# A change to a kernel

A Trainium2 kernel in raw Bass. Each change is traced through the code before it is run; then its result is given, and at the end why.

## The inputs

From the reference program:

~~~python
D_MODEL = 1024
BATCH = 1
SEQ = 256
DEPTH = 2
N_A_LAYERS = DEPTH // 2
N_B_LAYERS = DEPTH - N_A_LAYERS
CONV_WIDTH = 3
FFN_HIDDEN = -(-8 * D_MODEL // (3 * 256)) * 256
N_HEADS = 16
N_KV_GROUPS = 4
HEADS_PER_GROUP = N_HEADS // N_KV_GROUPS
HEAD_DIM = 64
L_CMP = 32
D_CMP = 16
L_SLC = 64
N_SEL = 16
WINDOW = 512
CMP_HIDDEN = 256
Q_BLOCK = 64
N_KV_SETS = 6
RMS_EPS = 1e-5
NEG_INF = -1e30
FORCE_BONUS = 1e4
DEPTH_2 = 1
ATTN_WIDTH = D_MODEL // 2
ATTN_HEAD_DIM = 64
N_ATTN_HEADS = ATTN_WIDTH // ATTN_HEAD_DIM
MLSTM_WIDTH = D_MODEL - ATTN_WIDTH
N_MLSTM_HEADS = 4
MLSTM_HEAD_DIM = MLSTM_WIDTH // N_MLSTM_HEADS
MLSTM_CHUNK = 64
CONV_WIDTH_2 = 4
DILATED_PATTERNS = ((128, 1), (512, 4), (2048, 16))
ATTN_BLOCK = 128
ATTN_SCALE = ATTN_HEAD_DIM ** -0.5
D_FF = ((8 * D_MODEL // 3 + 255) // 256) * 256
N_MOD = 6
RMS_EPS_2 = 1e-6
IN_COLS = sum(IN_SPLITS)
_drawn_inputs = setup_inputs
def setup_inputs(seed=0):
    out = dict(first_inputs(seed))
    for name, value in second_inputs(seed + 1).items():
        if name != "x":
            out[name + "_2"] = value
    return out
def setup_inputs(seed=0):
    import zlib
    import numpy as np
    out = dict(_drawn_inputs(seed))
    spreads = {}
    factors = {'kv_norm': 7.14,
     'cmp_pe_k': 8.0,
     'cmp_pe_v': 8.0,
     'b_norm': 8.0,
     'f_norm': 2.959,
     'g_mix_2': 4.337,
     'b_conv_2': 64.0,
     'b_igate_2': 200.0,
     'q_norm_g_2': 8.0,
     'k_norm_g_2': 8.0,
     'mlstm_norm_g_2': 19.65,
     'g_ffn_2': 4.078}
    for name, (base, spread) in spreads.items():
        noise = np.random.default_rng([zlib.crc32(name.encode()), seed]).standard_normal(out[name].shape)
        drawn = base * np.exp(spread * noise) if base else spread * noise
        out[name] = __import__('jax').numpy.asarray(drawn.astype(out[name].dtype))
    for name, factor in factors.items():
        out[name] = (out[name] * factor).astype(out[name].dtype)
    return out
~~~

## The kernel

This version passes the check below. Parts that the changes do not touch are left out, as marked.

~~~python
from contextlib import ExitStack
import concourse.bass as bass
from concourse import mybir
F32 = mybir.dt.float32
F32R = mybir.dt.float32r
ALU = mybir.AluOpType
ACT = mybir.ActivationFunctionType
AX_X = mybir.AxisListType.X
P = 128
T = 256
TT = T // P
D = 1024
KT = D // P
FFN = 2816
FT = FFN // P
NH, NG = 16, 4
HD = 64
NH2 = 8
NM = 4
# ... lines 20 to 30 left out
CV, BG, AO = 0, 8, 12
# ... lines 32 to 36 left out
MX = F1 + FT
MO = MX + 14
F2 = MO + 4
GTOTAL = F2 + FT
FFNS = (F0, F1, F2)
MX_COLS = (0, 2, 1, 3, 4, 6, 5, 7, 10, 8, 11, 9, 12, 13)
# ... lines 43 to 64 left out
CHUNKS, CHUNK_OF = plan_chunks()
def layer_kernel(nc, t, out, last_stage=7):
    ctx = ExitStack()
    def sb(name, shape, dt=F32, on=ctx):
        return on.enter_context(nc.sbuf_tensor(name, shape, dt))
    def sem(name):
        return ctx.enter_context(nc.semaphore(name))
    g_raw = sb("g_raw", [P, 2, KT, 512])
    g_hi = sb("g_hi", [P, 2, KT, 256], F32R)
    g_lo = sb("g_lo", [P, 2, KT, 256], F32R)
    xres = sb("xres", [P, KT, T])
    opa_hi = sb("opa_hi", [P, KT, T], F32R)
    opa_lo = sb("opa_lo", [P, KT, T], F32R)
# ... lines 78 to 87 left out
    csil = sb("csil", [P, KT])
# ... lines 89 to 92 left out
    qg_raw = sb("qg_raw", [P, KT, 48], on=over_q)
    qg_hi = sb("qg_hi", [P, KT, 48], F32R, on=over_q)
    qg_lo = sb("qg_lo", [P, KT, 48], F32R, on=over_q)
    over_q.close()
    over_q = ExitStack()
    gain_sq = sb("gain_sq", [P, KT, P], on=over_q)
# ... lines 99 to 113 stand in the diff
    lstm_mask = sb("lstm_mask", [P, 384])
    sel4 = sb("sel4", [NM, NM, P])
    small = sb("small", [P, 64])
    cfac = sb("cfac", [P, TT, NH])
    over = ExitStack()
    ada_acc = sb("ada_acc", [P, 6 * D], on=over)
    ada_raw = sb("ada_raw", [P, 2, 2, 512], on=over)
    over.close()
    over = ExitStack()
    qk_a = sb("qk_a", [P, KT, T], on=over)
    v_a = sb("v_a", [P, TT, 512], on=over)
    qk_m = sb("qk_m", [P, KT, T], on=over)
# ... lines 126 to 133 stand in the diff
    opb_lo = sb("opb_lo", [P, KT, T], F32R, on=over_b)
    d_raw = sb("d_raw", [P, 2, 2, D], on=over_b)
    d_hi = sb("d_hi", [P, 2, D], F32R, on=over_b)
    d_lo = sb("d_lo", [P, 2, D], F32R, on=over_b)
    over_b.close()
    over_b = ExitStack()
# ... lines 140 to 163 left out
    rows = sb("rows", [NM, 7, T], on=over_b)
# ... lines 165 to 169 left out
    l_sq = sb("l_sq", [P, NM, T], on=over_b)
    l_out = sb("l_out", [P, NM, T], on=over_b)
    mix = sb("mix", [P, NM, T], on=over_b)
# ... lines 173 to 180 stand in the diff
    stored = sem("stored")
    consts = sem("consts")
    g_hi_made, g_lo_made = sem("g_hi_made"), sem("g_lo_made")
    d_hi_made, d_lo_made = sem("d_hi_made"), sem("d_lo_made")
    side_hi, side_lo = sem("side_hi"), sem("side_lo")
    g_done, g_evac = sem("g_done"), sem("g_evac")
    d_done, tail_done = sem("d_done"), sem("tail_done")
    opa_hi_made, opa_made = sem("opa_hi_made"), sem("opa_made")
    opb_hi_made, opb_made = sem("opb_hi_made"), sem("opb_made")
    csil_made = sem("csil_made")
    ada_added, ada_summed, mod_made = sem("ada_added"), sem("ada_summed"), sem("mod_made")
# ... lines 192 to 216 left out
    ls_done, ls_made, num_done, lsq_made = sem("ls_done"), sem("ls_made"), sem("num_done"), sem("lsq_made")
    den_done, den_sq, lss_done, lms_made = sem("den_done"), sem("den_sq"), sem("lss_done"), sem("lms_made")
# ... lines 219 to 225 stand in the diff
        return ap.rearrange("p k (two n) -> p k two n", two=2)
    def pair(bank, n=T):
# ... lines 228 to 230 left out
    def gbank(g):
        return 4 + g % 4
# ... lines 233 to 236 left out
    def par_col(name, i=0, n=1):
        return par[:, ROWS[name] + i:ROWS[name] + i + n]
    def raw_step(g):
        c = CHUNK_OF[g]
        return raw_cols(c % 2, g % 2, CHUNKS[c][0] == "pair")
    def raw_cols(slot, half, paired):
        if paired:
            return halves(g_raw[:, slot, :, :])[:, :, :, half * P:(half + 1) * P]
        return g_raw[:, slot, :, half * 256:(half + 1) * 256]
    def part_view(parts, g, paired):
        return halves(parts[:, g % 2, :, :]) if paired else parts[:, g % 2, :, :]
# ... lines 248 to 267 left out
    PT_NSA = 3 * NH // 2
    def c4(ap):
        return ap.rearrange("p (x n) -> p x n", n=16)
    A_FILL = {"n0": 0, "n1": 1, "n2": 2, "attn": 3, "n5": 4, "mix": 5, "n6": 6}
# ... lines 272 to 278 stand in the diff
            eng.wait_ge(res_added, {2: 0, 4: 4, 5: 8, 7: 12}[n] + j + 1)
    Y_BASE = {5: 0, 6: 8}
    glimit = {1: F0, 2: KV, 3: F1, 4: MX, 5: MO, 6: F2, 7: GTOTAL}[last_stage]
    climit = CHUNK_OF[glimit - 1] + 1
    def released(eng, c):
# ... lines 284 to 286 left out
        if kind == "cmp":
            eng.wait_ge(cmp_hid_done, g + 1)
        else:
            eng.wait_ge(g_hi_made, g + 2)
            eng.wait_ge(g_lo_made, g + 2)
# ... lines 292 to 295 left out
        for first, n, w in ((BG, 4, t["a_w_in"][0]), (AO, 4, t["a_w_out"][0]), (KV, 6, t["w_kv"]),
                            (QG, 4, t["b_w_qg"][0]), (WO, 4, t["b_w_o"][0]),
                            (MX, 14, t["w_in_2"][0]), (MO, 4, t["w_out_2"][0])):
# ... lines 299 to 308 left out
    def by_tile(w):
        return w.rearrange("(k p) n -> p k n", p=P)
    block = ctx.enter_context(nc.Block())
    @block.sync
    def _(sp):
# ... lines 314 to 317 left out
        def load_g(c):
# ... lines 319 to 326 left out
            wa, wb, ca, cb = weight_of(g)
# ... lines 328 to 330 left out
            if MX <= g < MO:
                for i in range(2):
                    col = 256 * MX_COLS[g - MX + i]
# ... lines 334 to 339 left out
        def load_d(f, c, slot):
            src = down_weight(f).rearrange("(c j p) n -> p c j n", j=2, p=P)
            sp.dma_start(d_raw[:, slot:slot + 1, :, :], src[:, bass.ds(c, 1), :, :]).then_inc(d_loaded[slot], 16)
        def load_ffn(f):
            c0, g0, d0, dc0 = CHUNK_OF[FFNS[f]], FFNS[f], FT * f, FT // 2 * f
            for c in range(3):
                load_g(c0 + c)
                if c == 0 and f > 0:
                    sp.wait_ge(g_done, (WO if f == 1 else MO) + 1)
                if dc0 + c >= 2:
                    sp.wait_ge(d_hi_made, 2 * (dc0 + c - 1))
                    sp.wait_ge(d_lo_made, 2 * (dc0 + c - 1))
                load_d(f, c, (dc0 + c) % 2)
            wa, wb = ffn_weights(f)
            with sp.Fori(0, 4) as i:
                for r in range(2):
                    sp.wait_ge(g_hi_made, i * 4 + (g0 + 4 + 2 * r))
                    sp.wait_ge(g_lo_made, i * 4 + (g0 + 4 + 2 * r))
                    load_pair((c0 + 3 + r) % 2, wa, wb, i * 512 + 256 * (3 + r), i * 512 + 256 * (3 + r))
                    sp.wait_ge(d_hi_made, i * 4 + (d0 + 4 + 2 * r))
                    sp.wait_ge(d_lo_made, i * 4 + (d0 + 4 + 2 * r))
                    load_d(f, i * 2 + (3 + r), (dc0 + 3 + r) % 2)
# ... lines 362 to 373 stand in the diff
            if g in FFNS:
                load_ffn(FFNS.index(g))
                c += FT // 2
            else:
# ... lines 378 to 381 left out
                if g == KV + 4:
                    sp.wait_ge(d_done, FT)
                    for w in range(2):
                        sp.dma_start(w2_k[:, :, w, :], t["cmp_w2_k"].rearrange("(a p) n -> p a n", p=P)).then_inc(w2_loaded, 16)
                    sp.dma_start(w2_v[:, :, :], t["cmp_w2_v"].rearrange("(a p) n -> p a n", p=P)).then_inc(w2_loaded, 16)
        for j in range(4):
            piece_ready(sp, last_stage, j)
            sp.dma_start(out[:, 2 * j:2 * j + 2, :], xres[:, 2 * j:2 * j + 2, :]).then_inc(stored, 16)
        sp.wait_ge(stored, 64)
    @block.gpsimd
    def _(pool):
        made = [0]
        def const(ins):
            made[0] += 1
            ins.then_inc(consts, 1)
            pool.wait_ge(consts, made[0])
        const(pool.memset(ident[:, :], 0.0))
        const(pool.affine_select(out=ident[:, :], in_=ident[:, :], compare_op=ALU.not_equal, fill=1.0,
                                 base=0, pattern=[[-1, P]], channel_multiplier=1))
# ... lines 401 to 406 left out
        def load_ada(first, last):
            for m in range(first, last):
                n, k = m // 4, m % 4 * 2
                if m >= 2:
                    pool.wait_ge(ada_added, 2 * (m - 1))
                pool.dma_start(ada_raw[:, m % 2, :, :],
                               w_ada[:, k:k + 2, n * 512:(n + 1) * 512]).then_inc(ada_loaded[m % 2], 16)
# ... lines 414 to 416 left out
        for a, lo, w in ((1, 0, 256), (0, 256, 128)):
# ... lines 418 to 423 left out
        const(pool.iota(cd, pattern=[[-P, TT], [16, 16]], base=0, channel_multiplier=-1,
                        allow_small_or_imprecise_dtypes=True))
        const(pool.tensor_scalar(cd, cd, 15.5, None, ALU.add))
        const(pool.affine_select(out=cd, in_=cd, compare_op=ALU.is_ge, fill=NEG, base=-31,
                                 pattern=[[P, TT], [-16, 16]], channel_multiplier=1))
# ... lines 429 to 432 left out
        const(pool.affine_select(out=any_vis[:, 0:1], in_=any_vis[:, 0:1], compare_op=ALU.is_ge, fill=0.0,
                                 base=-31, pattern=[[0, 1]], channel_multiplier=1))
        const(pool.memset(blk16, 1.0))
        const(pool.affine_select(out=blk16, in_=blk16, compare_op=ALU.is_ge, fill=0.0, base=0,
                                 pattern=[[-16, 8]], channel_multiplier=1))
        const(pool.affine_select(out=blk16, in_=blk16, compare_op=ALU.is_ge, fill=0.0, base=15,
                                 pattern=[[16, 8]], channel_multiplier=-1))
        const(pool.memset(lstm_mask[:, :], 0.0))
        for lo, w in ((0, 256), (256, 128)):
# ... lines 442 to 451 stand in the diff
            for h in range(NH):
                if h >= 2:
                    pool.wait_ge(shifted, h - 1)
                pool.tensor_scalar(bias_h[:, h % 2, :], dist[:, :], SLOPES[h], None, ALU.mult).then_inc(bias_made, 1)
        if last_stage >= 5:
            for k in range(KT):
# ... lines 458 to 471 stand in the diff
                                     pattern=[[1, 256]], channel_multiplier=-1))
            pool.wait_ge(comb_done, 2)
            const(pool.tensor_tensor(dil_count[:, :], dil_count[:, :], dil_mask[:, :], ALU.add))
# ... lines 475 to 478 left out
            const(pool.tensor_scalar(dil_mask[:, :], dil_count[:, :], 0.5, NEG, ALU.is_lt, ALU.mult))
            assert made[0] == c_dil
    @block.scalar
    def _(act):
        def split_g(g):
# ... lines 484 to 493 stand in the diff
            act.activation(part_view(g_hi, g, paired), raw_step(g), ACT.Copy).then_inc(g_hi_made, 1)
        def gained_hi(n, j, buf, signal, gain, first=0):
            piece_ready(act, n, j)
            for k in (2 * j, 2 * j + 1):
                act.activation(buf[:, k, :], xres[:, k, :], ACT.Identity, scale=par_col(gain, first + k)).then_inc(signal, 1)
        def squares(n, j):
            piece_ready(act, n, j)
            act.activation(ybuf[:, 2 * j:2 * j + 2, :], xres[:, 2 * j:2 * j + 2, :], ACT.Square).then_inc(sq_made, 1)
# ... lines 502 to 505 left out
        def product_and_gained(first, n, buf, signal, gain, gain_first):
            for s in range(5):
                if s < 4:
                    act.wait_ge(g_done, first + s + 1)
# ... lines 510 to 530 left out
        def ffn(f):
            g0, d0, c0, dc0 = FFNS[f], FT * f, CHUNK_OF[FFNS[f]], FT // 2 * f
            def step(i, r, tail=False, first=False, ahead=False):
                s4 = i * 4
                g = gu[:, r % 2, 0, :]
                if f < 2:
                    act.wait_ge(gu_made, s4 + (d0 + r + 1))
                    act.activation(g, g, ACT.Silu).then_inc(silu_made, 1)
                else:
                    act.wait_ge(g_done, s4 + (g0 + r + 1))
                    act.activation(g, ps[:, gbank(g0 + r), 0:T], ACT.Silu).then_inc(silu_made, 1)
                if not tail and not ahead:
                    c = c0 + (r + 2) // 2
                    act.wait_ge(g_loaded[c % 2], i * 32 + 32 * (c // 2 + 1))
                    act.wait_ge(g_done, s4 + (g0 + r + 1))
                    act.activation(part_view(g_hi, g0 + r, True), raw_cols(c % 2, r % 2, True),
                                   ACT.Copy).then_inc(g_hi_made, 1)
                act.wait_ge(hid_made, s4 + (d0 + r + 1))
                if not first or d0 + r >= 2:
                    act.wait_ge(d_done, s4 + (d0 + r - 1))
                act.activation(hid_hi[:, r % 2, :], gu[:, r % 2, 1, :], ACT.Copy).then_inc(hid_hi_made, 1)
                c = dc0 + r // 2
                free = None if first and d0 + r < 2 else s4 + (d0 + r - 1)
                split_d(r % 2, c % 2, i * 16 + 16 * (c // 2 + 1), free, r % 2)
                if tail:
                    split_g(g0 + 20 + r + 2)
# ... lines 557 to 595 stand in the diff
            act.activation(opb_hi[:, 2 * s:2 * s + 2, :], ybuf[:, 2 * s:2 * s + 2, :], ACT.Copy).then_inc(opb_hi_made, 1)
        product_and_gained(AO, 1, opa_hi, opa_hi_made, "f_norm", 0)
# ... lines 598 to 831 left out
    def _(dve):
# ... lines 833 to 837 left out
        def split_g(g):
            if g >= glimit:
                return
            paired = CHUNKS[CHUNK_OF[g]][0] == "pair"
            dve.wait_ge(g_hi_made, g + 1)
            dve.tensor_tensor(part_view(g_lo, g, paired), raw_step(g), part_view(g_hi, g, paired).bitcast(F32),
                              ALU.subtract).then_inc(g_lo_made, 1)
        def add_squares(n, pieces=(1, 2, 3)):
            for j in pieces:
                dve.wait_ge(sq_made, 4 * norm_index(n) + j + 1)
                ins = dve.tensor_tensor(ybuf[:, 0:2, :], ybuf[:, 0:2, :], ybuf[:, 2 * j:2 * j + 2, :], ALU.add)
# ... lines 849 to 852 left out
        def norm_parts(scale, fills):
            for hi, lo, hi_signal, hi0, lo_signal, gain, bias in fills:
# ... lines 855 to 859 left out
                for k in range(KT):
# ... lines 861 to 864 left out
                    if bias is None:
                        ins = dve.tensor_tensor(lo[:, k, :], ybuf[:, k, :], h, ALU.subtract)
                    else:
                        ins = dve.scalar_tensor_tensor(out=lo[:, k, :], in0=ybuf[:, k, :], scalar=mod_col(bias + k),
                                                       in1=h, op0=ALU.add, op1=ALU.subtract)
                    ins.then_inc(lo_signal, 1)
        def gained_lo(j, hi, lo, hi_signal, hi0, lo_signal, gain, first=0):
            for k in (2 * j, 2 * j + 1):
                dve.wait_ge(hi_signal, hi0 + k + 1)
                dve.scalar_tensor_tensor(out=lo[:, k, :], in0=xres[:, k, :], scalar=par_col(gain, first + k),
                                         in1=hi[:, k, :].bitcast(F32), op0=ALU.mult,
                                         op1=ALU.subtract).then_inc(lo_signal, 1)
# ... lines 877 to 881 left out
        def split_d(dslot, slot, n, j):
            dve.wait_ge(d_hi_made, n)
            dve.tensor_tensor(d_lo[:, dslot, :], d_raw[:, slot, j, :], d_hi[:, dslot, :].bitcast(F32),
                              ALU.subtract).then_inc(d_lo_made, 1)
        def ada_pair(f, i, q):
            m0 = 24 * f + q
            dve.wait_ge(ada_loaded[q % 2], i * 32 + 16 * (m0 // 2 + 1))
            acc = ada_acc[:, bass.ds(i * 512 + 3072 * f, 512)]
            for half in range(2):
                k, raw = 2 * q + half, ada_raw[:, q % 2, half, :]
                if k == 0:
                    ins = dve.tensor_scalar(acc, raw, csil[:, 0:1], None, ALU.mult)
                else:
                    dve.wait_ge(ada_added, i * 8 + 48 * f + k)
                    ins = dve.scalar_tensor_tensor(out=acc, in0=raw, scalar=csil[:, k:k + 1], in1=acc,
# ... lines 897 to 903 stand in the diff
                                     in1=par_col("g_ffn_2" if half else "g_mix_2", 0, 8),
                                     op0=ALU.add, op1=ALU.mult).then_inc(mod_made, 1)
        def ffn(f, norm, fill=None, gain=None, bias=None, follow=None):
            g0, d0, c0, dc0 = FFNS[f], FT * f, CHUNK_OF[FFNS[f]], FT // 2 * f
            def step(i, r, tail=False, ahead=False):
                s4 = i * 4
                g, u = gu[:, r % 2, 0, :], gu[:, r % 2, 1, :]
                if f < 2:
                    dve.wait_ge(g_done, s4 + (g0 + r + 1))
                    dve.tensor_tensor(gu[:, r % 2, :, :], pair(gbank(g0 + r)),
                                      rstd[:, :].unsqueeze(1).to_broadcast([P, 2, T]), ALU.mult).then_inc(gu_made, 1)
                    dve.wait_ge(gu_made, s4 + (d0 + r + 1))
                    dve.wait_ge(silu_made, s4 + (d0 + r + 1))
                    dve.tensor_tensor(u, g, u, ALU.mult).then_inc(hid_made, 1)
                else:
                    dve.wait_ge(silu_made, s4 + (d0 + r + 1))
                    dve.tensor_tensor(u, g, ps[:, gbank(g0 + r), T:2 * T], ALU.mult).then_inc(hid_made, 1)
                if not tail and not ahead:
                    c = c0 + (r + 2) // 2
                    dve.wait_ge(g_hi_made, s4 + (g0 + r + 3))
                    dve.tensor_tensor(part_view(g_lo, g0 + r, True), raw_cols(c % 2, r % 2, True),
                                      part_view(g_hi, g0 + r, True).bitcast(F32), ALU.subtract).then_inc(g_lo_made, 1)
                dve.wait_ge(hid_hi_made, s4 + (d0 + r + 1))
                dve.tensor_tensor(hid_lo[:, r % 2, :], u, hid_hi[:, r % 2, :].bitcast(F32),
                                  ALU.subtract).then_inc(hid_lo_made, 1)
                c = dc0 + r // 2
# ... lines 930 to 937 stand in the diff
                invert_rms(norm)
            else:
# ... lines 940 to 942 left out
            if f == 0:
                dve.wait_ge(csil_made, 1)
            if f == 1:
                dve.wait_ge(mod_made, 1)
# ... lines 947 to 953 stand in the diff
            for r in range(2):
                step(5, r, tail=True)
            for j in range(4):
# ... lines 957 to 966 left out
                for k in (2 * j, 2 * j + 1):
                    ins = dve.scalar_tensor_tensor(out=xres[:, k, :], in0=pair(j)[:, k % 2, :], scalar=mod_col(40 + k),
                                                   in1=xres[:, k, :], op0=ALU.mult, op1=ALU.add)
                ins.then_inc(res_added, 1)
            if follow:
                follow(3)
        def evac(ins, g):
# ... lines 974 to 987 stand in the diff
            z, u = zpad[:, i % 2, :], ybuf[:, i, :]
            evac(dve.tensor_tensor(z[:, 4:T + 4], ps[:, gbank(g), T:2 * T], gu[:, i % 2, 0, :], ALU.mult), g)
            own(dve.tensor_tensor(z[:, 4:T + 4], z[:, 4:T + 4], r_sq, ALU.mult))
            own(dve.tensor_scalar(u, z[:, 2:T + 2], par_col("a_conv", i), None, ALU.mult))
# ... lines 992 to 1010 stand in the diff
                if s < 4:
                    dve.wait_ge(g_done, first + s + 1)
                    x = xres[:, 2 * s:2 * s + 2, :]
                    evac(dve.tensor_tensor(x, pair(gbank(first + s)), x, ALU.add), first + s)
# ... lines 1015 to 1025 left out
        if last_stage >= 3:
# ... lines 1027 to 1040 left out
            for s in range(6):
# ... lines 1042 to 1066 left out
                if s == 0:
                    dve.wait_ge(kv_copied, 1)
# ... lines 1069 to 1074 stand in the diff
                evac(dve.scalar_tensor_tensor(out=q_t[:, 2 * s:2 * s + 2, :], in0=pair(gbank(g)), scalar=HD ** -0.5,
                                              in1=r_both, op0=ALU.mult, op1=ALU.mult), g)
# ... lines 1077 to 1088 left out
            dve.wait_ge(consts, c_block1)
# ... lines 1090 to 1137 left out
            for j in range(NH // 2 + 2):
# ... lines 1139 to 1143 left out
                if j >= 2:
                    dve.wait_ge(opa_hi_made, 8 * A_FILL["attn"] + j - 1)
                    dve.tensor_tensor(opa_lo[:, j - 2, :], ps[:, 7, 0:T],
                                      opa_hi[:, j - 2, :].bitcast(F32), ALU.subtract).then_inc(opa_made, 1)
# ... lines 1148 to 1150 left out
        if last_stage >= 5:
            total = gu[:, 1, :, :]
            for j in range(1, 4):
                dve.wait_ge(sq_made, 4 * 4 + j + 1)
                ins = dve.tensor_tensor(total, ybuf[:, 0:2, :] if j == 1 else total, ybuf[:, 2 * j:2 * j + 2, :], ALU.add)
                if j < 3:
                    own(ins)
                else:
                    ins.then_inc(sq_added, 1)
# ... lines 1160 to 1162 left out
            dve.scalar_tensor_tensor(out=r_next, in0=rstd[:, :], scalar=1e-6 * D, in1=ps[:, 0, T:2 * T],
                                     op0=ALU.mult, op1=ALU.add).then_inc(ms_made, 1)
# ... lines 1165 to 1171 stand in the diff
                evac(dve.tensor_copy(qk_a[:, 2 * b:2 * b + 2, :], pair(gbank(g))), g)
            def scale_residual(s):
                for k in (2 * s, 2 * s + 1):
                    ins = dve.scalar_tensor_tensor(out=xres[:, k, :], in0=xres[:, k, :],
                                                   scalar=par_col("final_norm", k), in1=rstd[:, :],
                                                   op0=ALU.mult, op1=ALU.mult)
                ins.then_inc(res_added, 1)
            def scale_heads(s):
                dve.wait_ge(qk_root, s + (3 if s < 2 else 5))
                for k in (2 * MX_COLS[s], 2 * MX_COLS[s] + 1):
                    ins = dve.scalar_tensor_tensor(out=qk_a[:, k, :], in0=qk_a[:, k, :],
                                                   scalar=q_gain if k < 4 else par_col("k_norm_g_2"),
                                                   in1=ybuf[:, k, :], op0=ALU.mult, op1=ALU.mult)
                ins.then_inc(qk_made, 1)
# ... lines 1186 to 1222 left out
            def conv(n):
                for w in (1, 2, 3):
                    for a in range(2):
# ... lines 1226 to 1230 left out
                        ins = dve.scalar_tensor_tensor(out=qk_m[:, i, :], in0=zpad[:, a, 1 + w:T + 1 + w],
                                                       scalar=par_col("w_conv_2", 8 * w + i), in1=qk_m[:, i, :],
                                                       op0=ALU.mult, op1=ALU.add)
                        if w < 3:
                            links[0] += 1
                            ins.then_inc(dve_own, 1)
                ins.then_inc(conv_made, 1)
# ... lines 1238 to 1248 left out
            own(dve.reciprocal(rstd[:, :], rstd[:, :]))
            split_g(MX + 2)
# ... lines 1251 to 1273 stand in the diff
            split_g(MX + 8)
            dve.wait_ge(a_turned, 1)
            dve.wait_ge(emt_made, 1)
            dve.tensor_copy(a_col[:, :, :], ps[:, 2, 256:264].rearrange("p (a n) -> p a n", a=TT)).then_inc(a_made, 1)
# ... lines 1278 to 1299 left out
        if last_stage >= 6:
# ... lines 1301 to 1332 left out
            for s in range(4):
                dve.wait_ge(g_done, MO + s + 1)
                for a in range(2):
                    k = 2 * s + a
                    ins = dve.scalar_tensor_tensor(out=xres[:, k, :], in0=pair(gbank(MO + s))[:, a, :],
# ... lines 1338 to 1347 left out
    def _(pe):
        def g_step(g, hi, lo, ready, tokens_out=False, waited=False, ks=range(KT), first_half=None):
            slot = g % 2
            b = gbank(g)
            if not waited and ks[0] == 0:
                pe.wait_ge(g_hi_made, g + 1)
                pe.wait_ge(g_lo_made, g + 1)
                if g >= 4:
                    g_free(g - 4)
            for k in ks:
                ready(k)
                if first_half is not None:
                    hi, lo = first_half if k < 4 else (opa_hi, opa_lo)
                for a in range(2):
                    for n, (w, x) in enumerate(((g_hi, hi), (g_hi, lo), (g_lo, hi))):
                        wt, xt = w[:, slot, k, :], x[:, k, :]
                        st = dict(start=(k == 0 and a == 0 and n == 0), stop=(k == KT - 1 and n == 2),
                                  skip_group_check=True)
                        if tokens_out:
                            mm = pe.matmul(pair(b)[:, a, :], xt[:, a * P:(a + 1) * P], wt, **st)
                        else:
                            mm = pe.matmul(pair(b)[:, a, :], wt[:, a * P:(a + 1) * P], xt, **st)
            if ks[-1] == KT - 1:
                mm.then_inc(g_done, 1)
        def g_free(g):
            for f, first in enumerate(FFNS):
                if first <= g < first + FT:
                    pe.wait_ge(hid_made, FT * f + g - first + 1)
# ... lines 1376 to 1380 left out
        def no_wait(k):
            pass
        def filled(signal, before, per=1):
            return lambda k: pe.wait_ge(signal, before + k // per + 1)
        def a_filled(fill):
            return filled(opa_made, 8 * A_FILL[fill])
        def sum_squares(n):
# ... lines 1388 to 1390 left out
                    pe.wait_ge(sq_made, 4 * norm_index(n) + 4)
                mm = pe.matmul(ps[:, 0, 0:T], ones[:, :], ybuf[:, k, :], start=(k == 0), stop=(k == (7 if n == 6 else 1)))
# ... lines 1393 to 1399 stand in the diff
        def both_squares():
            pe.wait_ge(consts, c_gain)
            for k in range(KT):
# ... lines 1403 to 1411 left out
        def ffn(f, norm, hi, lo, ready):
            g0, d0 = FFNS[f], FT * f
# ... lines 1414 to 1416 left out
            g_step(g0 + 1, hi, lo, no_wait)
# ... lines 1418 to 1431 left out
            def both(i, r, s):
                pe.wait_ge(g_hi_made, i * 4 + (g0 + r + 3))
                pe.wait_ge(g_lo_made, i * 4 + (g0 + r + 3))
# ... lines 1435 to 1438 left out
                g_step(g0 + r + 2, hi, lo, no_wait, waited=True)
# ... lines 1440 to 1443 left out
                for r in range(4):
                    both(i, r, None)
# ... lines 1446 to 1453 stand in the diff
            g_step(BG + s, opa_hi, opa_lo, no_wait)
        for s in range(4):
            g_step(AO + s, opb_hi, opb_lo, filled(opb_made, 0, 2))
        if last_stage >= 2:
            ffn(0, 1, opa_hi, opa_lo, a_filled("n1"))
        if last_stage >= 3:
            for s in range(6):
                g_step(KV + s, opa_hi, opa_lo, a_filled("n2") if s == 0 else no_wait, tokens_out=s in (3, 5))
# ... lines 1462 to 1468 left out
            def cmp_hidden(w):
                c = CHUNKS.index(("cmp", w))
                pe.wait_ge(b_cmp_made, 2 * w + 2)
                pe.wait_ge(g_loaded[c % 2], 32 * (c // 2 + 1))
# ... lines 1473 to 1542 left out
            def values(j):
# ... lines 1544 to 1546 left out
                else:
                    pe.wait_ge(opa_made, 8 * A_FILL["attn"] + j)
# ... lines 1549 to 1558 left out
            for j in range(NH // 2 + 1):
# ... lines 1560 to 1563 left out
                if j < NH // 2:
                    turn(j)
            for s in range(4):
                g_step(WO + s, opa_hi, opa_lo, a_filled("attn") if s == 0 else no_wait)
# ... lines 1568 to 1574 stand in the diff
                for a, lo, w in ((1, 0, 256), (0, 256, 128)):
                    for i, r in ((0, 4), (1, 16)):
# ... lines 1577 to 1587 stand in the diff
                if s == 1:
                    pe.wait_ge(comb_done, 2)
# ... lines 1590 to 1594 left out
            def dil_scores(p):
# ... lines 1596 to 1601 left out
                else:
                    pe.wait_ge(shifted, NH + 2 * p)
# ... lines 1604 to 1610 left out
            def dil_turn(p):
# ... lines 1612 to 1618 left out
                for e in range(2):
                    pe.wait_ge(scaled, NH + 2 * p + e + 1)
# ... lines 1621 to 1636 left out
            def cast_args(heads):
                for m in heads:
# ... lines 1639 to 1651 stand in the diff
                    pe.wait_ge(rows_made, 1)
                    for m in range(NM):
                        mm = pe.matmul(ps[32 * m:32 * m + 32, 2, 0:T], sel4[:, m, 0:32], rows[:, 6, :], start=True, stop=True)
                    mm.then_inc(emt_cast, 1)
                    for a in range(TT):
# ... lines 1657 to 1662 stand in the diff
                    dil_turn(0)
                if s == 8:
                    pe.wait_ge(shifted, NH + 4)
# ... lines 1666 to 1679 left out
        if last_stage >= 6:
            def mix_step(s, ks):
                g_step(MO + s, None, None, a_filled("mix") if s == 0 else no_wait, ks=ks, first_half=(dil_hi, dil_lo))
# ... lines 1683 to 1738 left out
def kernel(**inputs):
# ... lines 1740 to 1743 left out
    laid = {name: np.ascontiguousarray(value) for name, value in inputs.items()}
    packed = []
    for name in ROWS:
        a = laid.pop(name)
        if name in ("q_norm_g_2", "k_norm_g_2"):
# ... lines 1749 to 1755 stand in the diff
        a = np.ascontiguousarray(value)
        arrays["in_" + name] = a
# ... lines 1758 to 1764 left out
~~~

## The check

Each version is built for the chip and then run in the instruction-level simulator with its race detector on. The run must end, and the outputs must be finite and agree with the reference within bounds. A version can fail by a data race, a semaphore race, a deadlock, NaN or inf, wrong values, a read of memory that it has not written, or a refusal by the build. The simulator fills memory that was never written with NaN and refuses most reads of bytes that still belong to an earlier tile.

## Change 1, to the kernel above

~~~diff
--- before.py
+++ after.py
@@ -99,15 +99,18 @@
     sb("pad_q", [P, 3 * KT * 48 - KT * P], on=over_q)
     ctx.push(over_q)
     if_raw = sb("if_raw", [P, KT, 8])
-    if_hi = sb("if_hi", [P, KT, 8], F32R)
-    if_lo = sb("if_lo", [P, KT, 8], F32R)
-    if_bias = sb("if_bias", [NM, 2])
+    if_hi = sb("if_hi", [P, KT, 36], F32R)
+    if_lo = sb("if_lo", [P, KT, 36], F32R)
+    if_bias = sb("if_bias", [36, 1])
     gates = sb("gates", [P, TT, 48])
     nmax = sb("nmax", [P, 2, 8])
     zsum = sb("zsum", [P, 2, 8])
     fac = sb("fac", [P, 2, 8])
     dist = sb("dist", [P, 384])
-    cmp_bias = sb("cmp_bias", [P, TT, NH, 16])
+    over_c = ExitStack()
+    cmp_bias = sb("cmp_bias", [P, TT, NH, 16], on=over_c)
+    over_c.close()
+    comb = sb("comb", [16, 2, T])
     any_vis = sb("any_vis", [P, TT])
     dil_count = sb("dil_count", [P, 384])
     dil_mask = sb("dil_mask", [P, 384])
@@ -126,8 +129,7 @@
     v_m = sb("v_m", [P, TT, 512], on=over)
     og_s = sb("og_s", [P, NM, T], on=over)
     a_col = sb("a_col", [P, TT, NM], on=over)
-    comb = sb("comb", [16, 2, T], on=over)
-    sb("pad_a", [P, 8192 - 7168 - 8 - 512], on=over)
+    sb("pad_a", [P, 8192 - 7168 - 8], on=over)
     ctx.push(over)
     over_b = ExitStack()
     opb_hi = sb("opb_hi", [P, KT, T], F32R, on=over_b)
@@ -173,8 +175,9 @@
     over_b.close()
     sb("over_b_extent", [P, 12288])
     ps = ctx.enter_context(nc.psum_tensor("ps", [P, 8, 512], F32))
-    x_loaded, par_loaded, side_loaded = sem("x_loaded"), sem("par_loaded"), sem("side_loaded")
-    g_loaded, first_loaded = [sem("g_loaded0"), sem("g_loaded1")], sem("first_loaded")
+    first_hi, first_lo = sem("first_hi"), sem("first_lo")
+    x_loaded, par_loaded, side_loaded = [sem("x_loaded0"), sem("x_loaded1")], sem("par_loaded"), sem("side_loaded")
+    g_loaded, first_loaded = [sem("g_loaded0"), sem("g_loaded1")], [sem("first_loaded0"), sem("first_loaded1")]
     d_loaded = [sem("d_loaded0"), sem("d_loaded1")]
     ada_loaded = [sem("ada_loaded0"), sem("ada_loaded1")]
     w2_loaded, pad_made, kc_zeroed = sem("w2_loaded"), sem("pad_made"), sem("kc_zeroed")
@@ -219,7 +222,7 @@
     lroot_made, lroot_cast, mix_made = sem("lroot_made"), sem("lroot_cast"), sem("mix_made")
     dve_own = sem("dve_own")
     conv_ready_made = sem("conv_ready_made")
-    c_basic, c_block1 = 6, 6 + 21
+    c_basic, c_block1 = 6, 6 + 23
     c_gain = c_block1 + 8
     c_comb, c_dil = c_gain + 3, c_gain + 3 + 6
     def halves(ap):
@@ -272,7 +275,7 @@
     B_FILL = {"b": 4, "n3": 12}
     def piece_ready(eng, n, j):
         if n == 0:
-            eng.wait_ge(x_loaded, 16)
+            eng.wait_ge(x_loaded[j // 2], 16)
         elif n in (1, 3, 6):
             eng.wait_ge(g_evac, evacs({1: AO, 3: WO, 6: MO}[n] + j))
         else:
@@ -362,12 +365,15 @@
         def load_side(eng):
             eng.dma_start(qg_raw[:, :, :], by_tile(t["b_w_qg"][0])[:, :, D:D + 48]).then_inc(side_loaded, 16)
             eng.dma_start(if_raw[:, :, :], by_tile(t["w_in_2"][0])[:, :, 3584:3592]).then_inc(side_loaded, 16)
-            eng.dma_start(if_bias[:, :], t["if_bias"]).then_inc(side_loaded, 16)
+            for i in range(2):
+                eng.dma_start(if_bias[32 * i:32 * i + NM, :], t["if_bias"][i]).then_inc(side_loaded, 16)
         wa, wb, ca, cb = weight_of(0)
-        for half, signal in ((0, first_loaded), (1, g_loaded[0])):
+        for k in (0, 4):
             for b, (w, col) in enumerate(((wa, ca), (wb, cb))):
-                sp.dma_start(raw_cols(0, half, True)[:, :, b, :],
-                             by_tile(w)[:, :, col + half * P:col + half * P + P]).then_inc(signal, 16)
+                sp.dma_start(raw_cols(0, 0, True)[:, k:k + 4, b, :],
+                             by_tile(w)[:, k:k + 4, col:col + P]).then_inc(first_loaded[k // 4], 16)
+        for b, (w, col) in enumerate(((wa, ca), (wb, cb))):
+            sp.dma_start(raw_cols(0, 1, True)[:, :, b, :], by_tile(w)[:, :, col + P:col + 2 * P]).then_inc(g_loaded[0], 16)
         c = 1
         while c < climit:
             g = CHUNKS[c][1] if CHUNKS[c][0] != "cmp" else -1
@@ -442,10 +448,13 @@
             m = lstm_mask[:, lo:lo + w]
             const(pool.affine_select(out=m, in_=m, compare_op=ALU.is_ge, fill=NEG, base=0,
                                      pattern=[[1, w]], channel_multiplier=-1))
+        const(pool.memset(if_hi[:, :, NM:32].bitcast(F32), 0.0))
+        const(pool.memset(if_lo[:, :, NM:32].bitcast(F32), 0.0))
         const(pool.memset(sel4[:, :, :], 0.0))
         const(pool.affine_select(out=sel4[:, :, :], in_=sel4[:, :, :], compare_op=ALU.not_equal, fill=1.0,
                                  base=0, pattern=[[-1, NM], [0, P]], channel_multiplier=1))
         assert made[0] == c_block1
+        pool.wait_ge(first_loaded[1], 32)
         load_ada(0, 26)
         if last_stage >= 3:
             pool.wait_ge(gate_done, 1)
@@ -458,14 +467,13 @@
                 g = par_col("final_norm", k)
                 const(pool.tensor_scalar(gain_sq[:, k, :], ones[:, :], g, g, ALU.mult, ALU.mult))
             assert made[0] == c_gain
-            load_ada(26, 48)
-            pool.wait_ge(ada_added, 96)
             const(pool.memset(comb[:, :, :], 0.0))
             for i, r in ((0, 4), (1, 16)):
                 v = comb[0:r, i, :].rearrange("p (m j) -> p m j", j=r)
                 const(pool.affine_select(out=v, in_=v, compare_op=ALU.not_equal, fill=1.0, base=0,
                                          pattern=[[0, T // r], [-1, r]], channel_multiplier=1))
             assert made[0] == c_comb
+            load_ada(26, 48)
             const(pool.memset(dil_mask[:, :], 1.0))
             band = dil_mask[:, 0:256]
             const(pool.affine_select(out=band, in_=band, compare_op=ALU.is_ge, fill=0.0, base=0,
@@ -484,10 +492,7 @@
             if g >= glimit:
                 return
             c = CHUNK_OF[g]
-            if g == 0:
-                act.wait_ge(first_loaded, 32)
-            else:
-                act.wait_ge(g_loaded[c % 2], 32 * (c // 2 + 1))
+            act.wait_ge(g_loaded[c % 2], 32 * (c // 2 + 1))
             if g >= 2:
                 act.wait_ge(g_done, g - 1)
             paired = CHUNKS[c][0] == "pair"
@@ -557,39 +562,47 @@
             if f < 2:
                 split_g(g0 + 2)
                 root(1 if f == 0 else 3)
+                split_g(g0 + 3)
             else:
                 root(6)
                 split_g(F2 + 1)
                 hi_of_y([(opa_hi, opa_hi_made, Y_BASE[6], 24)])
             for r in range(4):
-                step(0, r, first=True, ahead=f < 2 and r == 0)
+                step(0, r, first=True, ahead=f < 2 and r < 2)
             with act.Fori(1, 5) as i:
                 for r in range(4):
                     step(i, r)
             for r in range(2):
                 step(5, r, tail=True)
         act.dma_start(par[:, :], t["params"]).then_inc(par_loaded, 16)
-        act.dma_start(xres[:, :, :], t["x"]).then_inc(x_loaded, 16)
+        for k in (0, 4):
+            act.dma_start(xres[:, k:k + 4, :], t["x"][:, k:k + 4, :]).then_inc(x_loaded[k // 4], 16)
         act.wait_ge(consts, c_basic)
         act.activation(small[:, 12:14], eps[:, 0:2], ACT.Sqrt)
         act.wait_ge(par_loaded, 16)
-        split_g(0)
-        for j in range(4):
-            gained_hi(0, j, opa_hi, opa_hi_made, "a_norm")
+        for h, made in ((0, first_hi), (1, g_hi_made)):
+            ks = slice(4 * h, 4 * h + 4)
+            act.wait_ge(first_loaded[h], 32)
+            act.activation(part_view(g_hi, 0, True)[:, ks], raw_step(0)[:, ks], ACT.Copy).then_inc(made, 1)
+            for j in (2 * h, 2 * h + 1):
+                gained_hi(0, j, opa_hi, opa_hi_made, "a_norm")
         split_g(1)
         for j in range(4):
             squares(0, j)
         root(0)
-        act.activation(csil[:, :], par_col("c_2", 0, 8), ACT.Silu).then_inc(csil_made, 1)
+        split_g(CV + 2)
         for i in range(8):
             act.wait_ge(g_done, CV + i + 1)
             if i >= 2:
                 act.wait_ge(g_evac, i - 1)
             act.activation(gu[:, i % 2, 0, :], ps[:, gbank(CV + i), 0:T], ACT.Copy).then_inc(c_copied, 1)
-            split_g(CV + i + 2)
-        act.wait_ge(side_loaded, 48)
+            if i >= 1:
+                split_g(CV + i + 2)
+        act.activation(csil[:, :], par_col("c_2", 0, 8), ACT.Silu).then_inc(csil_made, 1)
+        act.wait_ge(side_loaded, 64)
         act.activation(qg_hi[:, :, :], qg_raw[:, :, :], ACT.Copy).then_inc(side_hi, 1)
-        act.activation(if_hi[:, :, :], if_raw[:, :, :], ACT.Copy).then_inc(side_hi, 1)
+        act.activation(if_hi[:, :, 0:NM], if_raw[:, :, 0:NM], ACT.Copy)
+        act.activation(if_hi[:, :, 32:36], if_raw[:, :, NM:2 * NM], ACT.Copy).then_inc(side_hi, 1)
         for s in range(4):
             split_g(BG + s + 2)
             act.wait_ge(g_evac, BG + s + 1)
@@ -897,7 +910,7 @@
                                                    op0=ALU.mult, op1=ALU.add)
                 ins.then_inc(ada_added, 1)
         def make_mod(half):
-            n, b = 24 * half, (5, gbank(MX + 1))[half]
+            n, b = 24 * half, (5, 3)[half]
             dve.wait_ge(ada_summed, half + 1)
             own(dve.tensor_tensor(mod[:, n:n + 24], ps[:, b, n:n + 24], par_col("b_ada_2", n, 24), ALU.add))
             dve.scalar_tensor_tensor(out=gmod[:, 8 * half:8 * half + 8], in0=mod[:, n + 8:n + 16], scalar=1.0,
@@ -930,8 +943,10 @@
                 split_d(r % 2, c % 2, s4 + (d0 + r + 1), r % 2)
                 if tail and r == 0:
                     split_g(g0 + 22)
+                elif ahead and r == 0:
+                    split_g(g0 + 3)
                 if f < 2:
-                    for q in (2 * r, 2 * r + 1) if tail else (r,):
+                    for q in (r,) if not tail else (0, 1) if r == 1 else ():
                         ada_pair(f, i, q)
             if f < 2:
                 split_g(g0 + 2)
@@ -947,7 +962,7 @@
                 own(dve.tensor_tensor(gmod[:, 0:8], gmod[:, 0:8], par_col("final_norm", 0, 8), ALU.mult))
                 own(dve.tensor_scalar(q_gain, par_col("q_norm_g_2"), HD ** -0.5, None, ALU.mult))
             for r in range(4):
-                step(0, r, ahead=f < 2 and r == 0)
+                step(0, r, ahead=f < 2 and r < 2)
             with dve.Fori(1, 5) as i:
                 for r in range(4):
                     step(i, r)
@@ -974,14 +989,19 @@
             ins.then_inc(g_evac, 1)
             dve.wait_ge(g_evac, evacs(g))
         dve.wait_ge(par_loaded, 16)
-        dve.wait_ge(x_loaded, 16)
-        split_g(0)
-        for j in range(4):
-            gained_lo(j, opa_hi, opa_lo, opa_hi_made, 0, opa_made, "a_norm")
+        for h, hi, lo in ((0, first_hi, first_lo), (1, g_hi_made, g_lo_made)):
+            ks = slice(4 * h, 4 * h + 4)
+            dve.wait_ge(x_loaded[h], 16)
+            dve.wait_ge(hi, 1)
+            dve.tensor_tensor(part_view(g_lo, 0, True)[:, ks], raw_step(0)[:, ks],
+                              part_view(g_hi, 0, True)[:, ks].bitcast(F32), ALU.subtract).then_inc(lo, 1)
+            for j in (2 * h, 2 * h + 1):
+                gained_lo(j, opa_hi, opa_lo, opa_hi_made, 0, opa_made, "a_norm")
         split_g(1)
         add_squares(0)
         invert_rms(0)
         own(dve.tensor_tensor(r_sq, rstd[:, :], rstd[:, :], ALU.mult))
+        split_g(CV + 2)
         for i in range(8):
             g = CV + i
             dve.wait_ge(c_copied, i + 1)
@@ -992,19 +1012,27 @@
             for w in (1, 2):
                 own(dve.scalar_tensor_tensor(out=u, in0=z[:, 2 + w:T + 2 + w], scalar=par_col("a_conv", 8 * w + i),
                                              in1=u, op0=ALU.mult, op1=ALU.add))
-            split_g(g + 2)
-        for n, (hi, lo, raw) in enumerate(((qg_hi, qg_lo, qg_raw), (if_hi, if_lo, if_raw))):
-            dve.wait_ge(side_hi, n + 1)
-            dve.tensor_tensor(lo[:, :, :], raw[:, :, :], hi[:, :, :].bitcast(F32), ALU.subtract).then_inc(side_lo, 1)
+            if i >= 1:
+                split_g(g + 2)
+        dve.wait_ge(side_hi, 1)
+        dve.tensor_tensor(qg_lo[:, :, :], qg_raw[:, :, :], qg_hi[:, :, :].bitcast(F32), ALU.subtract).then_inc(side_lo, 1)
+        dve.wait_ge(side_hi, 2)
+        for i in range(2):
+            c = slice(32 * i, 32 * i + NM)
+            ins = dve.tensor_tensor(if_lo[:, :, c], if_raw[:, :, NM * i:NM * i + NM], if_hi[:, :, c].bitcast(F32),
+                                    ALU.subtract)
+        ins.then_inc(side_lo, 1)
         for s in range(4):
             y = ybuf[:, 2 * s:2 * s + 2, :]
             own(dve.tensor_tensor(y, y, rstd[:, :].unsqueeze(1).to_broadcast([P, 2, T]), ALU.mult))
             dve.wait_ge(g_done, BG + s + 1)
             evac(dve.tensor_tensor(y, pair(gbank(BG + s)), y, ALU.mult), BG + s)
-            split_g(BG + s + 2)
+            if s < 3:
+                split_g(BG + s + 2)
             dve.wait_ge(opb_hi_made, s + 1)
             dve.tensor_tensor(opb_lo[:, 2 * s:2 * s + 2, :], y, opb_hi[:, 2 * s:2 * s + 2, :].bitcast(F32),
                               ALU.subtract).then_inc(opb_made, 1)
+        split_g(AO + 1)
         def add_product(first, *operand):
             hi, lo, hi_signal, hi0, lo_signal, gain, gain_first = operand
             for s in range(5):
@@ -1069,6 +1097,8 @@
                     cmp_blocks(0)
                 if s < 4:
                     gained_lo(s, opb_hi, opb_lo, opb_hi_made, B_FILL["b"], opb_made, "b_norm")
+                else:
+                    ada_pair(0, 5, s - 2)
             for s in range(4):
                 g = QG + s
                 dve.wait_ge(g_done, g + 1)
@@ -1165,7 +1195,6 @@
             dve.wait_ge(rms_made, 5)
             own(dve.reciprocal(r_next, r_next))
             norm_parts(r_next, [fill_a("n5", lambda k: gmod[:, k:k + 1], 0)])
-            make_mod(1)
             def evac_heads(s):
                 g, b = MX + s, MX_COLS[s]
                 dve.wait_ge(g_done, g + 1)
@@ -1251,23 +1280,26 @@
             scale_residual(0)
             evac_heads(1)
             dve.wait_ge(if_done, 1)
-            dve.wait_ge(side_loaded, 48)
+            dve.wait_ge(side_loaded, 64)
             for i in range(2):
-                dve.tensor_scalar(rows[:, i, :], ps[0:NM, 2, i * T:(i + 1) * T], if_bias[:, i:i + 1], None,
+                dve.tensor_scalar(rows[:, i, :], ps[32 * i:32 * i + NM, 2, 0:T], if_bias[32 * i:32 * i + NM, :], None,
                                   ALU.add).then_inc(if_in, 1)
             split_g(MX + 3)
             scale_residual(1)
             evac_heads(2)
             split_g(MX + 4)
             scale_residual(2)
+            ada_pair(1, 5, 2)
             evac_heads(3)
             split_g(MX + 5)
             scale_residual(3)
+            ada_pair(1, 5, 3)
             gate_rows()
             scale_heads(0)
             scale_heads(1)
             split_g(MX + 6)
             dil_shift(0)
+            make_mod(1)
             split_g(MX + 7)
             conv(0)
             dil_normalize(0)
@@ -1393,7 +1425,7 @@
             mm.then_inc(ss_done, 1)
         def ada_sum(half):
             pe.wait_ge(ada_added, 48 * half + 48)
-            b = (5, gbank(MX + 1))[half]
+            b = (5, 3)[half]
             for c in range(24 * half, 24 * half + 24):
                 mm = pe.matmul(ps[:, b, c:c + 1], ada_acc[:, c * P:(c + 1) * P], ones[:, 0:1], start=True, stop=True)
             mm.then_inc(ada_summed, 1)
@@ -1446,8 +1478,16 @@
             d_step(5, 0, 20)
             d_step(5, 1, 21)
         pe.wait_ge(consts, c_basic)
+        def first_ready(k):
+            if k == 0:
+                pe.wait_ge(first_hi, 1)
+                pe.wait_ge(first_lo, 1)
+            if k == 4:
+                pe.wait_ge(g_hi_made, 1)
+                pe.wait_ge(g_lo_made, 1)
+            pe.wait_ge(opa_made, k + 1)
         for s in range(8):
-            g_step(CV + s, opa_hi, opa_lo, a_filled("n0") if s == 0 else no_wait)
+            g_step(CV + s, opa_hi, opa_lo, first_ready if s == 0 else no_wait, waited=s == 0)
             if s == 0:
                 sum_squares(0)
         for s in range(4):
@@ -1568,7 +1608,6 @@
         if last_stage >= 4:
             ffn(1, 3, opb_hi, opb_lo, filled(opb_made, B_FILL["n3"]))
         if last_stage >= 5:
-            ada_sum(1)
             both_squares()
             def gate_inputs():
                 pe.wait_ge(consts, c_comb)
@@ -1577,11 +1616,10 @@
                         mm = pe.matmul(ps[:, 1, lo:lo + w], comb[0:r, i, a * P:(a + 1) * P], comb[0:r, i, 0:w],
                                        start=(i == 0), stop=(i == 1))
                 mm.then_inc(comb_done, 1)
-                for i in range(2):
-                    for k in range(KT):
-                        for n, (w, x) in enumerate(((if_hi, opa_hi), (if_hi, opa_lo), (if_lo, opa_hi))):
-                            mm = pe.matmul(ps[0:NM, 2, i * T:(i + 1) * T], w[:, k, NM * i:NM * i + NM], x[:, k, :],
-                                           start=(k == 0 and n == 0), stop=(k == KT - 1 and n == 2))
+                for k in range(KT):
+                    for n, (w, x) in enumerate(((if_hi, opa_hi), (if_hi, opa_lo), (if_lo, opa_hi))):
+                        mm = pe.matmul(ps[0:36, 2, 0:T], w[:, k, :], x[:, k, :],
+                                       start=(k == 0 and n == 0), stop=(k == KT - 1 and n == 2))
                 mm.then_inc(if_done, 1)
             def head_sums(s):
                 pe.wait_ge(qk_sq, s + 1)
@@ -1639,13 +1677,13 @@
                     x = ps[:, 3, m * T:(m + 1) * T] if m < 2 else ps[:, m - 2, 0:T]
                     pe.matmul(x, sel4[:, m, :], rows[:, 5, :], start=True, stop=True).then_inc(arg_cast, 1)
             for s in range(14):
-                if s == 1:
-                    pe.wait_ge(mod_made, 2)
                 g_step(MX + s, opa_hi, opa_lo, a_filled("n5") if s == 0 else no_wait, tokens_out=s in MX_V)
                 if s == 0:
                     gate_inputs()
                 if 1 <= s < 5:
                     head_sums(s - 1)
+                if s == 4:
+                    ada_sum(1)
                 if s == 5:
                     dil_scores(0)
                 if s == 6:
@@ -1657,6 +1695,7 @@
                         mm = pe.transpose(ps[:, 2, 256 + NM * a:256 + NM * a + NM], rows[:, 3, a * P:(a + 1) * P],
                                           ident[0:NM, 0:NM])
                     mm.then_inc(a_turned, 1)
+                    pe.wait_ge(mod_made, 2)
                     cast_args((0, 1))
                 if s == 7:
                     dil_scores(1)
@@ -1749,7 +1788,7 @@
             a = np.concatenate([a, a], axis=-1)
         packed.append(feature_rows(a))
     laid["params"] = np.concatenate(packed, axis=0).T
-    laid["if_bias"] = np.concatenate([laid.pop("b_igate_2"), laid.pop("b_fgate_2")], axis=0).T
+    laid["if_bias"] = np.concatenate([laid.pop("b_igate_2"), laid.pop("b_fgate_2")], axis=0).reshape(2, NM, 1)
     laid["x"] = laid["x"][0].T.reshape(KT, P, T).transpose(1, 0, 2)
     arrays, t = {}, {}
     for name, value in laid.items():
~~~

### Trace

1. Inventory, in diff order.
- SBUF: `if_hi`/`if_lo` become `[P, KT, 36]` and `if_bias` becomes `[36, 1]`. `comb` leaves `over` and lies on `cmp_bias`; `pad_a` grows by 512.
- Semaphores: `first_hi` and `first_lo` are new, and `x_loaded` and `first_loaded` become pairs. `c_block1` is 6 + 23.
- Loads: `x` and step 0's weights come in k-halves. `if_bias` takes two DMAs, so `side_loaded` ends at 64.
- Pool: two memsets, a wait on `first_loaded[1]`, and `comb` made before `load_ada(26, 48)` with the `ada_added` 96 wait gone.
- ACT/DVE: step 0 in halves; `split_g(CV + 2)` and `split_g(g0 + 3)` earlier, `split_g(AO + 1)` later, `csil` later.
- Ada: pairs (f,5,2) and (f,5,3) leave the FFN tail. `ada_sum(1)` and `make_mod(1)` move into MX and use bank 3, not 7.
- PE: `first_ready`; the gate matmul writes `ps[0:36, 2, 0:T]`.

2. Halved start. SP issues two DMAs on each `first_loaded[h]`, so 32 is the full total. ACT converts k 0..3 and raises `first_hi`, then k 4..7 and raises `g_hi_made` to 1. DVE mirrors this with `first_lo` and `g_lo_made`. PE passes `waited=True`, which drops the two weight waits; the `g_free` wait does not apply for g = 0. `first_ready(0)` waits `first_hi`, `first_lo` and `opa_made` 1, and `first_ready(4)` waits `g_hi_made` 1 and `g_lo_made` 1. Each k still waits `opa_made` k+1, and no matmul reads an unconverted half. For x, `piece_ready` waits `x_loaded[j // 2]`, and the DVE waits `x_loaded[h]` before reading that half.

3. Does the raw slot survive? The second column half lands under `g_loaded[0]`, 2×16 = 32, and `split_g(1)` waits 32·(0+1) = 32. Chunk c=2 would wait 64. The counts match.

4. CV splits. `split_g(2)` on ACT waits `g_done` 1, which PE raises from step 0 alone. Then i=1 splits 3, and i=7 splits 9. i=0 splits nothing, so every index occurs once. DVE has the same sequence, and its `g_hi_made` 3 implies PE finished step 0, freeing slot 0.

5. BG. DVE splits 10, 11, 12 at s = 0..2 and 13 after the loop. PE's AO+0 needs only 13 increments, that is g = 12, so nothing waits in a circle. ACT's split of 13 needs `g_done` 12, which is all of BG.

6. FFN 0 and 1. ACT splits g0+2, runs the root, then splits g0+3 after `g_done` g0+2. PE reaches that with `g_step(g0 + 1)`, which needs no SiLU. Steps r=0,1 at i=0 skip; r=2 resumes with g0+4. DVE splits g0+3 at the end of r=0 and skips at r=1. With f=2, `ahead` is False, and the old path remains.

7. Ada pairs. i = 0..4 with r = 0..3 gives 20 pairs. Tail r=0 gives none and r=1 gives q = 0,1. KV s = 4,5 gives q = 2,3: 24 pairs, 48 increments. Pair (0,5,2) is m=22 and waits `ada_loaded[0]` 160+32 = 192, the twelfth load on slot 0. The `ada_added` wait for k=4 is 44, already reached.

8. Could Pool lag in a circle? `load_ada(0, 26)` ends on m=25, which waits 48, raised by the DVE at KV s=5. For that the DVE needs no const beyond block 1. For f=1, m=47 waits 92, reached in the FFN tail (46 pairs). The last load does not depend on MX. The call of `ada_sum(0)` is not printed; the printed lines after `ffn(0)` go straight to KV step 0, so it is not before that step. Its exact place stays open.

9. Does delayed half 1 get overwritten? In `over`, floats: `qk_a` 0..2048, `v_a` 2048..3072, `qk_m` 3072..5120, `v_m` 5120..6144, `og_s` 6144..7168, `a_col` up to 7176, pad 1016. `acc` for f=1 lies at 3072..6144 and `ada_raw` at 6144..8192. `evac_heads(0..3)` writes only `qk_a`, first-half bytes already consumed. `qk_m` belongs to MX+5 and later; PE runs `ada_sum(1)` after s=4, and the Trainium skill's tensor engine page states that matmuls complete in program order. Hence `g_done` MX+6 covers the sum's reads.

10. Circle around `ada_sum(1)`? PE waits 96 after `g_step(MX+4)` and `head_sums(3)`. DVE raises 94 after `scale_residual(2)` and 96 after `scale_residual(3)`; before the 96 it needs `split_g(MX+5)`, which depends on `g_done` MX+4, and the evacuation of MX+3. All precede PE's wait. `make_mod(1)` sits after `split_g(MX+6)` and `dil_shift(0)`, fed by s=5 scores. PE's `mod_made` 2 wait comes after `g_step(MX+6)`. No cycle.

11. Bank 3. Old bank 7 would collide with MX+5 data, but bank 3 is outside `gbank`. Before it, FFN 1's `pair(3)` was consumed, since MX+0 waits the n5 fill. After it, `cast_args((0, 1))` writes bank 3 behind `mod_made` 2. The banks of `head_sums` and `dil_scores` are in left-out lines; the `comb_done` wait in `head_sums(1)`, beside `comb`'s bank 1, suggests banks 0 and 1 for the former.

12. `comb` on `cmp_bias`: 2·16·16 = 512 floats per partition against 2·256 = 512. Who still reads `cmp_bias`? Pool reaches `comb` after the `bias_h` loop, whose h=15 waits `shifted` 14, so the DVE is deep in the window heads. The bias carries all 16 heads in one tile, consistent with use before that loop, though the read is left out. Then `c_comb` is still c_gain + 3, and PE waits it before reading `comb`.

13. Gates. Columns 4..31 of both parts are zeroed under consts 21+2 = 23, and PE waits `c_comb`. ACT writes 0..3 and 32..35, signalling on the second; DVE subtracts both ranges with matching raw slices, and signals on the last. Output row 0..3 holds input gates, 32..35 forget gates. DVE reads `ps[32*i:...]` with `if_bias[32*i:...]`, one PSUM tensor plus a pointer scalar starting on the same partition, which avoids the hang condition requiring two SBUF tensor inputs. Reshape `(2, NM, 1)` matches `t["if_bias"][i]`, and 4×16 = 64 closes both waits. Bank 2's later user waits `rows_made`.

14. Build. Fixed SBUF growth is 2·8·28·4 = 1792 bytes less 4; the total cannot be formed because declarations are left out. The memset through `.bitcast(F32)` into a float32r buffer writes exact zeros; the Trainium skill does not say whether a producer of that type is demanded.

15. Weighing. No printed line yields a fault; every count and wait found closes. The riskiest new access is `comb` over `cmp_bias`, held by `pool.wait_ge(shifted, h - 1)`; next comes the build's view of space and of the bitcast memsets. The forecast is a pass.

Verdict before the run: it passes the check (chance of passing: 77 in 100).

### Result

The version passed the check. It also gave the right result on a Trainium2 chip.

## Why change 1 passed

A near version failed with a semaphore race:

~~~text
SemaphoreRace: Activation (I-680) waits for semaphore $107 first_loaded >= 32, which can be met by SP (I-52) (incremented it to 16), SP (I-53) (incremented it to 32) and also by SP (I-54) (incremented it to 48), SP (I-55) (incremented it to 64): on hardware the wait may pass after either.
~~~

From that version to this one:

~~~diff
--- before.py
+++ after.py
@@ -177,6 +177,6 @@
     ps = ctx.enter_context(nc.psum_tensor("ps", [P, 8, 512], F32))
     first_hi, first_lo = sem("first_hi"), sem("first_lo")
-    x_loaded, par_loaded, side_loaded = sem("x_loaded"), sem("par_loaded"), sem("side_loaded")
-    g_loaded, first_loaded = [sem("g_loaded0"), sem("g_loaded1")], sem("first_loaded")
+    x_loaded, par_loaded, side_loaded = [sem("x_loaded0"), sem("x_loaded1")], sem("par_loaded"), sem("side_loaded")
+    g_loaded, first_loaded = [sem("g_loaded0"), sem("g_loaded1")], [sem("first_loaded0"), sem("first_loaded1")]
     d_loaded = [sem("d_loaded0"), sem("d_loaded1")]
     ada_loaded = [sem("ada_loaded0"), sem("ada_loaded1")]
@@ -276,5 +276,5 @@
     def piece_ready(eng, n, j):
         if n == 0:
-            eng.wait_ge(x_loaded, 16 * (j // 2 + 1))
+            eng.wait_ge(x_loaded[j // 2], 16)
         elif n in (1, 3, 6):
             eng.wait_ge(g_evac, evacs({1: AO, 3: WO, 6: MO}[n] + j))
@@ -372,5 +372,5 @@
             for b, (w, col) in enumerate(((wa, ca), (wb, cb))):
                 sp.dma_start(raw_cols(0, 0, True)[:, k:k + 4, b, :],
-                             by_tile(w)[:, k:k + 4, col:col + P]).then_inc(first_loaded, 16)
+                             by_tile(w)[:, k:k + 4, col:col + P]).then_inc(first_loaded[k // 4], 16)
         for b, (w, col) in enumerate(((wa, ca), (wb, cb))):
             sp.dma_start(raw_cols(0, 1, True)[:, :, b, :], by_tile(w)[:, :, col + P:col + 2 * P]).then_inc(g_loaded[0], 16)
@@ -455,5 +455,5 @@
                                  base=0, pattern=[[-1, NM], [0, P]], channel_multiplier=1))
         assert made[0] == c_block1
-        pool.wait_ge(first_loaded, 64)
+        pool.wait_ge(first_loaded[1], 32)
         load_ada(0, 26)
         if last_stage >= 3:
@@ -577,5 +577,5 @@
         act.dma_start(par[:, :], t["params"]).then_inc(par_loaded, 16)
         for k in (0, 4):
-            act.dma_start(xres[:, k:k + 4, :], t["x"][:, k:k + 4, :]).then_inc(x_loaded, 16)
+            act.dma_start(xres[:, k:k + 4, :], t["x"][:, k:k + 4, :]).then_inc(x_loaded[k // 4], 16)
         act.wait_ge(consts, c_basic)
         act.activation(small[:, 12:14], eps[:, 0:2], ACT.Sqrt)
@@ -583,5 +583,5 @@
         for h, made in ((0, first_hi), (1, g_hi_made)):
             ks = slice(4 * h, 4 * h + 4)
-            act.wait_ge(first_loaded, 32 * h + 32)
+            act.wait_ge(first_loaded[h], 32)
             act.activation(part_view(g_hi, 0, True)[:, ks], raw_step(0)[:, ks], ACT.Copy).then_inc(made, 1)
             for j in (2 * h, 2 * h + 1):
@@ -992,5 +992,5 @@
         for h, hi, lo in ((0, first_hi, first_lo), (1, g_hi_made, g_lo_made)):
             ks = slice(4 * h, 4 * h + 4)
-            dve.wait_ge(x_loaded, 16 * h + 16)
+            dve.wait_ge(x_loaded[h], 16)
             dve.wait_ge(hi, 1)
             dve.tensor_tensor(part_view(g_lo, 0, True)[:, ks], raw_step(0)[:, ks],
~~~

The easiest place to break is the halved first load. Weights and `x` now arrive in k-halves, and each engine starts on half 0 while half 1 may still be in flight. In the near version both halves counted on one `first_loaded`: SP's I-52 and I-53 take it to 16 and 32, I-54 and I-55 to 48 and 64. Activation I-680 waits for 32. The message says either pair can meet that wait, so ACT might convert bytes not yet landed.

The deciding rule comes from the message and from the Trainium skill's DMA page: DMAs in flight on one semaphore mix their partial completions, so an intermediate total does not say which transfer landed. This version sends each half to `first_loaded[k // 4]`, and `act.wait_ge(first_loaded[h], 32)` is the full total of two DMAs on that semaphore. Pool's `first_loaded[1]` wait at 32 is likewise full.

`x` has the same shape: one DMA of 16 per `x_loaded[k // 4]`, awaited by `eng.wait_ge(x_loaded[j // 2], 16)` and by the DVE. The near version's wait at 16 on a shared `x_loaded` likely had the same fault; the message does not name it. Downstream, `first_ready` holds PE on `first_hi` and `first_lo`, then on `g_hi_made` and `g_lo_made` at k = 4.

The trace in hindsight. The forecast was right. Step 2 decided it: "SP issues two DMAs on each `first_loaded[h]`, so 32 is the full total". It noted the split `x_loaded` waits but did not spell out that a shared semaphore would let the other half's increments count. The recount holds: 24 ada pairs give 48 increments, the pair with m = 22 waits 192, and four side DMAs give 64.

Steps 8, 9, 11 and 12 leaned on left-out lines: the place of `ada_sum(0)`, the writers of `qk_m`, the banks of `head_sums` and `dil_scores`, and the read of `cmp_bias`. The pass shows that the checker found no fault there. It also settles step 14's doubts about space and the bitcast memsets for the build.

To carry over. When one load is split so that consumers can start on the first part, check that parts in flight together have their own semaphores, and that every wait asks for the full total of the DMAs counting on it, except those whose increments are ordered after the wait or after the increments it counts.
